# A change to a kernel

A Trainium2 kernel in raw Bass. Each change is traced through the code before it is run; then its result is given, and at the end why.

## The inputs

From the reference program:

~~~python
D_MODEL = 1024
BATCH = 1
SEQ = 256
DEPTH = 2
HEAD_DIM = 64
N_HEADS = D_MODEL // HEAD_DIM
SB_HEADS = N_HEADS // 4
DIL_HEADS = N_HEADS - SB_HEADS
DIL_PATTERNS = ((128, 1), (512, 4), (2048, 16))
DIL_GROUP_HEADS = DIL_HEADS // len(DIL_PATTERNS)
OUT_WIDTH = (SB_HEADS + DIL_GROUP_HEADS) * HEAD_DIM
BLOCK = 128
N_BUCKETS = 32
MAX_DISTANCE = 2048
D_FF = 2816
RWKV_HEAD = 64
RWKV_HEADS = D_MODEL // RWKV_HEAD
D_DECAY_LORA = 64
D_AAA_LORA = 64
D_GATE_LORA = 160
NORM_EPS = 1e-6
GN_EPS = 64e-5
NEG_INF = -1e30
N_EVEN = (DEPTH + 1) // 2
N_ODD = DEPTH // 2
GRID_W = 64
CTX_LEN = 256
Q_BLOCK = 128
ROPE_THETA = 10000.0
EPS = 1e-6
N_MOD = 6
N_BRANCH = 3
CONV_DIM = 512
CONV_WIDTH = 31
MLA_HEADS = 8
MLA_Q_RANK = 384
MLA_KV_RANK = 256
MLA_NOPE = 64
MLA_ROPE = 32
MLA_V = 64
MLA_QK = MLA_NOPE + MLA_ROPE
GQA_HEADS = 8
GQA_KV_HEADS = 2
GQA_HEAD_DIM = 64
GQA_GROUP = GQA_HEADS // GQA_KV_HEADS
FFN_CONV_WIDTH = 3
MLA_SCALE = MLA_QK ** -0.5
def setup_inputs(seed=0):
    out = dict(first_inputs(seed))
    for name, value in second_inputs(seed + 1).items():
        if name != "x":
            out[name + "_2"] = value
    return out
def setup_inputs(seed=0):
    import zlib
    import numpy as np
    out = dict(_drawn_inputs(seed))
    spreads = {}
    factors = {'attn_q_norm': 7.578,
     'attn_k_norm': 7.41,
     'rw_w1': 8.0,
     'rw_w2': 8.0,
     'rw_a1': 3.104,
     'rw_a2': 3.08,
     'rw_kk': 5.546,
     'rw_lnx_g': 2.925,
     'rw_lnx_b': 8.0,
     'ctx_2': 4.494,
     'b_mod_2': 5.698,
     'g_norm1_2': 8.0,
     'g_norm2_2': 3.517,
     'b_gate_2': 8.0,
     'conv_dw_b_2': 8.0,
     'conv_ln_g_2': 8.0,
     'conv_ln_b_2': 8.0,
     'g_q_a_2': 8.0,
     'w_q_b_2': 3.815,
     'g_kv_a_2': 8.0,
     'g_mla_q_2': 8.0,
     'g_mla_k_2': 8.0,
     'g_gqa_q_2': 8.0,
     'g_gqa_k_2': 8.0,
     'ffn_dw_b_2': 8.0}
    for name, (base, spread) in spreads.items():
        noise = np.random.default_rng([zlib.crc32(name.encode()), seed]).standard_normal(out[name].shape)
        drawn = base * np.exp(spread * noise) if base else spread * noise
        out[name] = __import__('jax').numpy.asarray(drawn.astype(out[name].dtype))
    for name, factor in factors.items():
        out[name] = (out[name] * factor).astype(out[name].dtype)
    return out
~~~

## The kernel

This version passes the check below. Parts that the changes do not touch are left out, as marked.

~~~python
from contextlib import ExitStack
import concourse.bass as bass
import concourse.mybir as mybir
import numpy as np
F32 = mybir.dt.float32
F32R = mybir.dt.float32r
BF16 = mybir.dt.bfloat16
ALU = mybir.AluOpType
ACT = mybir.ActivationFunctionType
AX_X = mybir.AxisListType.X
P = 128
D = 1024
# ... lines 13 to 17 left out
FPAIRS = FF // 256
# ... lines 19 to 21 left out
SB_HEADS, DIL_HEADS, GROUP = 4, 12, 4
# ... lines 23 to 25 left out
CONV, TAPS = 512, 31
QR, KVR = 384, 256
MH, NOPE, ROPE, QK = 8, 64, 32, 96
GH, GKV = 8, 2
DEPTH = 2
ROPE_COLS = 2 * P + 4 * S
FTILES = 3 * FPAIRS
MOD_GROUP = 3
MOD_GROUPS = DEPTH * 48 // MOD_GROUP
MOD_FFNS = 4
MOD_ROUNDS = MOD_GROUPS // MOD_FFNS
QUARTERS = 4
RING = 3
BLOCKS = 16
TILE = BLOCKS * P
# ... lines 41 to 46 left out
VCOL = {}
# ... lines 48 to 53 left out
CCOL = {}
# ... lines 55 to 60 left out
def dilated_valid(head, dist):
    group = head // GROUP
# ... lines 63 to 125 left out
SPLIT_AT = 18920
STREAM_H_AT = 29416
ARENA = STREAM_H_AT + KT * S
HALF = TILE // 2
class Link:
    def __init__(self, eng, sem):
        self.eng, self.sem, self.n, self.loop = eng, sem, 0, 0
    def mark(self, ins):
        ins.then_inc(self.sem, 1)
        self.n += 1
    def wait(self):
        self.eng.wait_ge(self.sem, self.loop + self.n)
# ... lines 138 to 142 left out
        self.pe, self.ring, self.loaded, self.freed, self.n = pe, ring, loaded, freed, 0
        self.pending = False
    def take(self, blocks=1):
# ... lines 146 to 157 left out
def build(nc, d, out, ffn_tiles, stream_tiles):
    tiles = d["weights"].shape[0]
    ctx = ExitStack()
    with ctx:
        def sb(name, cols, dt=F32, parts=P):
            return ctx.enter_context(nc.sbuf_tensor(name, [parts, cols], dt))
        def sem(name):
            return ctx.enter_context(nc.semaphore(name))
        ring = ctx.enter_context(nc.sbuf_tensor("ring", [P, RING, TILE], F32))
# ... lines 167 to 169 left out
        half_parts = ctx.enter_context(nc.sbuf_tensor("half_parts", [P, 3, 2, HALF], F32R))
# ... lines 171 to 182 left out
        w_parts = parts("w_parts", SPLIT_AT, 2, 2, TILE)
# ... lines 184 to 251 left out
        mod_w = [carve(4096, MOD_GROUP, D), carve(11752, MOD_GROUP, D)]
        cond_row = [carve(7168, D), carve(17896, D)]
# ... lines 254 to 258 left out
        mod = [vec[:, VCOL["mod"] + 96 * l:VCOL["mod"] + 96 * l + 96].rearrange("p (m c) -> p m c", c=2) for l in range(DEPTH)]
# ... lines 260 to 262 left out
        rope = carve(10472, ROPE_COLS)
# ... lines 264 to 282 left out
        std_m = carve(6264, MH, S)
        prob = carve(5240, 2, 2, 512)
        pT = [carve(7288, 2 * NT, S), glu_gate]
        STREAMS = [dict(i=0, x=cx, cond=1, layer=0, slot=0, rope=False, full=True, ready="c_ready", need=0),
# ... lines 287 to 290 left out
        FULL = {0: 0, 1: 1, 3: 2}
# ... lines 292 to 304 left out
        loaded = [sem(f"tile_loaded{i}") for i in range(RING)]
        mod_in = [sem(f"mod_loaded{i}") for i in range(2)]
        NAMES = """freed const_loaded x_loaded zero_set pe_step act_step dve_step pool_step
            sq_ready ss_ready std_ready h_ready x_ready gate_ready up_ready gate_used act_ready down_done bank_done h_scaled
            mm_ready mm_evac proj_ready bias_in bias_mm bias_row bias_out bias_ready flip_ready flip_used
            v_ready v_evac qk_sq qk_ss qk_std qk_normed sb_z sb_abs sb_log sb_sp sb_cum sb_arg sb_w sb_o merged_ready
# ... lines 311 to 317 stand in the diff
        block = ctx.enter_context(nc.Block())
        @block.sync
        def _(sp):
# ... lines 321 to 323 left out
            for t in range(RING):
                sp.dma_start(ring[:, t, :], d["weights"][t]).then_inc(loaded[t], 16)
            rounds = tiles // RING
            with sp.Fori(1, rounds) as r:
                for t in range(RING):
                    sp.wait_ge(s["freed"], (r - 1) * RING + t + 1)
                    sp.dma_start(ring[:, t, :], d["weights"][bass.ds(r * RING + t, 1)].rearrange("a p n -> (a p) n"))\
                      .then_inc(loaded[t], 16)
            for t in range(rounds * RING, tiles):
                sp.wait_ge(s["freed"], t - RING + 1)
                sp.dma_start(ring[:, t % RING, :], d["weights"][t]).then_inc(loaded[t % RING], 16)
            sp.wait_ge(s["x_ready"], 10 * QUARTERS)
            sp.dma_start(out.rearrange("p (k t) -> p k t", k=KT), x[:]).then_inc(s["out_done"], 16)
            sp.wait_ge(s["out_done"], 16)
        @block.gpsimd
# ... lines 339 to 381 stand in the diff
            pool.dma_start(one_hot, d["one_hot"]).then_inc(s["bias_in"], 16)
            pool.dma_start(dmask, d["dmask"]).then_inc(s["bias_in"], 16)
# ... lines 384 to 387 left out
            pool.dma_start(flipped, bass.AP(scratch, 0, [[1, P], [384, DIL_HEADS], [1, S]])).then_inc(s["bias_ready"], 16)
# ... lines 389 to 394 left out
            for c in range(NT):
                for l in range(6):
                    for b in range(NB):
# ... lines 398 to 401 left out
                        at = CCOL["levels_t"] + l * P
# ... lines 403 to 410 left out
            ffn(3)
            def gated_channels(t):
                edge = TAPS // 2
                pool.wait_ge(s["mm_evac"], t["mm"] + 11)
                link.mark(nc.gpsimd.memset(glu[:, :, 0:edge], 0.0))
# ... lines 416 to 436 stand in the diff
            mm_n = [0]
            def norm(n):
                for k in range(KT):
                    if k % 2 == 0:
                        pe.wait_ge(s["sq_ready"], QUARTERS * n + k // 2 + 1)
# ... lines 442 to 461 left out
            def ffn(n, h_need):
                base, t0, u0 = n * FPAIRS, ffn_tiles[n], n * FTILES
                assert w.n == t0 * BLOCKS
                pe.wait_ge(s["std_ready"], h_need)
# ... lines 466 to 482 stand in the diff
                            if m == k == 0:
# ... lines 484 to 491 stand in the diff
                            if m == 0 and k % 2 == 0:
                                pe.wait_ge(s["h_high"], QUARTERS * n + k // 2 + 1)
# ... lines 494 to 500 stand in the diff
                            if m == 0 and k % 2 == 0:
                                pe.wait_ge(s["h_low"], QUARTERS * n + k // 2 + 1)
# ... lines 503 to 511 stand in the diff
                                                act_parts[:, buf, 0, cols], act_parts[:, buf, 1, cols], False, last and r == 1)
                            if r == m == 0:
                                first.then_inc(s["freed"], 1)
                            if last and r == 1 and m % 2 == 1 and m < KT - 1:
# ... lines 516 to 531 left out
            def attention(h_need):
                pe.wait_ge(s["h_ready"], QUARTERS * h_need)
# ... lines 534 to 594 left out
                def turn(j):
                    pe.wait_ge(s["dl_p"], j + 1)
                    for g in range(3):
                        for c in range(3):
                            cols = slice(c * P, (c + 1) * P)
# ... lines 600 to 766 left out
            halves = [0]
            def split_block():
                opens = w.n % (BLOCKS // 2) == 0
# ... lines 770 to 775 left out
                high, low = [half_parts[:, (halves[0] - 1) % 3, part, b:b + P] for part in range(2)]
# ... lines 777 to 785 left out
            def split_one(blocks):
                pe.wait_ge(s["mm_evac"], mm_n[0] - 3)
                for m in blocks:
                    for k in range(KT):
                        high, low, opens = split_block()
# ... lines 791 to 797 left out
            def split_opening(i):
                for m in range(2):
# ... lines 800 to 802 left out
                    blocks = [split_block() for _ in range(KT)]
# ... lines 804 to 818 left out
            def stream(t):
                i, full, slot = t["i"], t["full"], t["slot"]
                flat = lambda v: v.rearrange("p a b -> p (a b)")
# ... lines 822 to 993 left out
        def _(actv):
# ... lines 995 to 997 left out
            def norm(n, src, need):
                count = need[1]
                for p in range(QUARTERS):
                    if need[0] in (s["x_ready"], s["c_ready"]):
                        actv.wait_ge(need[0], QUARTERS * (count - 1) + p + 1)
# ... lines 1003 to 1006 left out
                a(std[:, 0, 0:S], ps[:, 4, 0:S], ACT.Sqrt, bias=NORM_EPS, scale=1.0 / D).then_inc(s["std_ready"], 1)
            def shifted_high(n, l, cond, at, high, ready):
                for q in range(QUARTERS):
                    actv.wait_ge(s["h_scaled"], QUARTERS * (n - 6) + q + 1)
                    for k in (2 * q, 2 * q + 1):
                        ins = a(high[:, k, :], h[:, k, :], ACT.Identity, bias=mod[l][:, at + k, cond:cond + 1])
                    ins.then_inc(s[ready], 1)
            def splitter(n):
                t0 = ffn_tiles[n]
                def high(t, i=0):
                    at, to = (t0 + t) % RING, (t0 + t) % 2
# ... lines 1018 to 1024 stand in the diff
                    high(0)
                def begin(h_need):
                    for q in range(QUARTERS):
                        actv.wait_ge(s["h_ready"], QUARTERS * (h_need - 1) + q + 1)
                        a(h_parts[:, 0, 2 * q:2 * q + 2, :], h[:, 2 * q:2 * q + 2, :], ACT.Copy).then_inc(s["h_high"], 1)
                    high(1)
                return high, high_first, begin
            def ffn(n, h_need):
                base = n * FPAIRS
                high, _, begin = splitter(n)
                def step(j, buf, i, t, tiles=3, first=False):
                    actv.wait_ge(s["gate_ready"], base + j + 1)
                    if not first:
                        actv.wait_ge(s["act_ready"], base + j - 1)
                    a(silu_g[:, buf, :], ps[:, 2 * buf, :], ACT.Silu).then_inc(s["gate_used"], 1)
                    for k in range(tiles):
                        high(t + k, i)
                begin(h_need)
                step(0, 0, 0, 2, tiles=2, first=True)
                actv.wait_ge(s["cond_in"], 32 * (n + 1))
                a(cond_row[0], cond_row[0], ACT.Silu)
                a(cond_row[1], cond_row[1], ACT.Silu).then_inc(s["cond_ready"], 1)
                step(1, 1, 0, 4, first=True)
                with actv.Fori(1, (FPAIRS - 1) // 2) as i:
                    for half in range(2):
                        step(2 * i + half, half, i, 1 + 3 * half)
                step(FPAIRS - 1, 0, 0, FTILES - 2, tiles=2)
# ... lines 1052 to 1166 left out
            def conv_ffn(n, t):
                base, at = n * FPAIRS, (n - 4) * FPAIRS
                high, _, _ = splitter(n)
                def step(j, buf, i, t, first=False):
                    def side_out(side, need, done):
                        actv.wait_ge(s[need], base + j + 1)
                        a(gp[buf][:, 2 * side:2 * side + 2, 1:S + 1], ps[:, 2 * buf + side, :].rearrange("p (m t) -> p m t", m=2),
                          ACT.Copy).then_inc(s[done], 1)
# ... lines 1175 to 1182 stand in the diff
                    a(silu_g[:, buf, :], tc[buf][:, 0:2, :].rearrange("p m t -> p (m t)"), ACT.Silu).then_inc(s["silu_ready"], 1)
# ... lines 1184 to 1191 stand in the diff
                high(6)
                with actv.Fori(1, (FPAIRS - 1) // 2) as i:
                    for half in range(2):
                        step(2 * i + half, half, i, 1 + 3 * half)
                        high(2 + 3 * half, i)
                        high(3 + 3 * half, i)
                step(FPAIRS - 1, 0, 0, FTILES - 2)
                high(FTILES - 1)
            halves = [0]
            def high_halves(t, upto):
                while halves[0] < t["half"] + upto:
                    u = halves[0]
                    tile, half = divmod(t["halves"][u - t["half"]], 2)
                    tile += stream_tiles[t["i"]]
                    actv.wait_ge(loaded[tile % RING], 16 * (tile // RING + 1))
                    if u >= 3:
                        actv.wait_ge(s["half_used"], u - 1)
                    a(half_parts[:, u % 3, 0, :], ring[:, tile % RING, half * HALF:(half + 1) * HALF], ACT.Copy).then_inc(s["half_high"], 1)
                    halves[0] += 1
# ... lines 1211 to 1214 left out
            def stream(t):
# ... lines 1216 to 1244 left out
                evac(k_g[:, slot:slot + S], cols=slice(0, S), fold=0, square=sq_g[:, 4, :], squared="in_sq")
                ahead(t)
                actv.wait_ge(s["mm_ready"], mm_n[0] + 1)
                a(v_g[:, slot // P:slot // P + NT, :], ps[:, mm_n[0] % 4, :].rearrange("p (m t) -> p m t", m=2)[:, :, 0:P], ACT.Copy)\
                    .then_inc(s["mm_evac"], 1)
                mm_n[0] += 1
                if full:
                    evac(glu_gate[:, 0:2, :], ACT.Sigmoid)
                    evac(glu_gate[:, 2:4, :], ACT.Sigmoid)
                actv.wait_ge(s["in_ss"], i + 1)
                root = lambda dst, src, n: a(dst, src, ACT.Sqrt, bias=NORM_EPS, scale=1.0 / n)
                root(stds[:, 0, :], ps[:, 4, 0:S], KVR)
                if full:
                    root(stds[:, 1, :], ps[:, 4, S:2 * S], QR)
                    root(stds[:, 2:6, :].rearrange("p m t -> p (m t)"), ps[:, 5:7, :].rearrange("p b t -> p (b t)"), HD)
                root(stds[:, 6, :], ps[:, 7, 0:S], HD).then_inc(s["in_std"], 1)
                if full:
                    evac(glu[:, 0:2, TAPS // 2:TAPS // 2 + S])
# ... lines 1263 to 1272 left out
                def merge_gates(first, count):
                    for m in range(2 * first, 2 * (first + count)):
                        evac(gates[:, m, :], ACT.Sigmoid, bias=V("b_gate", 24 * l + m), cols=slice((m % 2) * S, (m % 2 + 1) * S), fold=0,
                             last=m % 2 == 1)
                std_flat, sums = std_m[0:QK].rearrange("p m t -> p (m t)"), ps[0:QK, 4:8, :].rearrange("p b t -> p (b t)")
                if full:
# ... lines 1279 to 1281 left out
                    actv.wait_ge(s["in_normed"], 2 * i + 2)
                    root(std_flat, sums, QK).then_inc(s["mq_std"], 1)
                actv.wait_ge(s["mm_evac"], mm_n[0] if not full else mm_n[0] - 2)
                a(sq[0:QK], k_m[0:QK, :, slot:slot + S], ACT.Square).then_inc(s["mk_sq"], 1)
# ... lines 1286 to 1288 left out
                else:
                    actv.wait_ge(s["in_normed"], 2 * i + 2)
# ... lines 1291 to 1315 left out
                actv.wait_ge(s["glu_ss"], n + 1)
                root(std[:, 0, 0:S], ps[:, 5, 0:S], CONV).then_inc(s["glu_std"], 1)
                actv.wait_ge(s["glu_norm"], n + 1)
                for k in range(4):
                    ins = a(conv[:, k, :], conv[:, k, :], ACT.Silu, bias=V("conv_ln_b", 4 * l + k))
                ins.then_inc(s["glu_out"], 1)
# ... lines 1322 to 1336 left out
            high_first(2, s["freed"], ffn_tiles[2] - 1)
            norm(3, x[:], (s["x_ready"], 3))
            ffn(2, 4)
            norm(4, x[:], (s["x_ready"], 4))
            rwkv()
            high_first(3, s["y_ready"], 4)
            norm(5, x[:], (s["x_ready"], 5))
            ffn(3, 6)
# ... lines 1345 to 1352 stand in the diff
        def _(dve):
            link = Link(dve, s["dve_step"])
            tt, ts, stt = nc.vector.tensor_tensor, nc.vector.tensor_scalar, nc.vector.scalar_tensor_tensor
# ... lines 1356 to 1362 left out
            def splitter(n):
                t0, u0 = ffn_tiles[n], n * FTILES
                def minus(out, whole, high):
# ... lines 1366 to 1373 stand in the diff
                        dve.wait_ge(s["h_high"], QUARTERS * n + q + 1)
                        minus(h_parts[:, 1, ks, :], h[:, ks, :], h_parts[:, 0, ks, :]).then_inc(s["h_low"], 1)
                    low(1)
                def activation(j, buf, gate, up, first):
                    whole = act[:, buf].rearrange("p r t -> p (r t)")
# ... lines 1379 to 1382 left out
                    minus(act_parts[:, buf, 1, :], whole, act_parts[:, buf, 0, :]).then_inc(s["act_ready"], 1)
# ... lines 1384 to 1386 left out
            def shifted_low(l, cond, at, high, low, need, count, ready):
                for q in range(QUARTERS):
                    dve.wait_ge(s[need], QUARTERS * count + q + 1)
# ... lines 1390 to 1393 left out
            def ffn(n, then=None):
                base = n * FPAIRS
                low, begin, activation = splitter(n)
                def modulate_tile(i, half, q):
                    if q == 0:
                        dve.wait_ge(mod_in[half], 16 * (n * MOD_ROUNDS // 2 + i))
                        if half == 1:
                            dve.wait_ge(s["mod_used"], n * MOD_ROUNDS + 2 * i - 1)
                    for c, into in enumerate((mod_prod[:, q, :], mod_w[half][:, q, :])):
                        at = MOD_GROUP * half + q
                        ins = nc.vector.tensor_tensor_reduce(into, mod_w[half][:, q, :], cond_row[c], 1.0, 0.0, ALU.mult, ALU.add,
                                                             mod_part[:, at, c:c + 1])
# ... lines 1406 to 1424 stand in the diff
                dve.wait_ge(s["cond_ready"], n + 1)
                rounds, before = (FPAIRS - 1) // 2 - 1, link.n
                with dve.Fori(1, rounds + 1) as i:
# ... lines 1428 to 1430 left out
                    dve.wait_ge(s["mod_used"], n * MOD_ROUNDS + 2 * i)
                    at = VCOL["mod"] + 4 * MOD_GROUP * (n * MOD_ROUNDS // 2 + i - 1)
                    sums = vec[:, bass.ds(at, 4 * MOD_GROUP)]
                    tt(sums, sums, mod_part.rearrange("p m c -> p (m c)"), ALU.add).then_inc(s["mod_done"], 1)
                    dve.wait_ge(s["mod_done"], n * MOD_ROUNDS // 2 + i)
# ... lines 1436 to 1440 left out
                for b in range(4):
# ... lines 1442 to 1446 left out
                    stt(out=xb, in0=ps[:, 4 + b, :], scalar=0.5, in1=xb, op0=ALU.mult, op1=ALU.add).then_inc(s["x_ready"], 1)
            def add_projection(n):
                for p in range(4):
                    dve.wait_ge(s["proj_ready"], 4 * n + p + 1)
                    xb = x[:, 2 * p:2 * p + 2, :].rearrange("p m t -> p (m t)")
                    tt(xb, xb, ps[:, p, :], ALU.add).then_inc(s["x_ready"], 1)
# ... lines 1453 to 1456 left out
            def attention(mm0):
                keep = sbc[:, 0:SBW]
                neg = sbc[:, SBW:2 * SBW]
                flat = lambda v: v.rearrange("p a b -> p (a b)")
# ... lines 1461 to 1508 left out
            def rwkv(mm0):
                flat = lambda v: v.rearrange("p a b -> p (a b)")
# ... lines 1511 to 1630 left out
            def conv_ffn(n, t):
                base, at, l = n * FPAIRS, (n - 4) * FPAIRS, t["layer"]
                xb, cond = t["x"], t["cond"]
# ... lines 1634 to 1636 left out
                low, _, activation = splitter(n)
                def step(j, buf, i, t, first=False):
                    def taps(side):
                        for tap, q in [(tap, 2 * side + m) for tap in range(3) for m in range(2)]:
                            f = (22 if q < 2 else 0) + 2 * j + q % 2
                            src = gp[buf][:, q, tap:tap + S]
                            if tap == 0:
                                link.mark(ts(tc[buf][:, q, :], src, col(f + w_at), col(f + b_at), ALU.mult, ALU.add))
                                continue
                            dve.wait_ge(link.sem, link.loop + link.n - 1 + (q % 2 if tap == 2 else 0))
                            ins = stt(out=tc[buf][:, q, :], in0=src, scalar=col(f + w_at + 44 * tap), in1=tc[buf][:, q, :],
                                      op0=ALU.mult, op1=ALU.add)
                            if tap == 1:
                                link.mark(ins)
                            else:
# ... lines 1652 to 1662 stand in the diff
                    if t + 2 < FTILES:
                        low(t + 2, i)
                shifted_low(l, cond, 24, h_parts[:, 0], h_parts[:, 1], "h_high", n, "h_low")
                low(1)
                step(0, 0, 0, 1, first=True)
                step(1, 1, 0, 4, first=True)
                rounds, before = (FPAIRS - 1) // 2 - 1, link.n
                with dve.Fori(1, rounds + 1) as i:
                    link.loop = (i - 1) * 20
                    for half in range(2):
                        step(2 * i + half, half, i, 1 + 3 * half)
# ... lines 1674 to 1679 stand in the diff
                    elif m % 2 == 0:
                        dve.wait_ge(s["bank_done"], 3 * n + m // 2 + 1)
                    ins = stt(out=xb[:, m, :], in0=ps[:, 4 + m // 2, (m % 2) * S:(m % 2 + 1) * S], scalar=mod[l][:, 40 + m, cond:cond + 1],
# ... lines 1683 to 1701 stand in the diff
                    ins = scale(kva[:, k, :], V("g_kv_a", 2 * l + k), stds[:, 0, :])
                ins.then_inc(s["in_normed"], 1)
                gqa = stds[:, 2 if full else 6:7, :]
                link(nc.vector.reciprocal(flat(gqa), flat(gqa)))
                if full:
# ... lines 1707 to 1714 stand in the diff
                                link.mark(ts(conv[:, b, :], src, wt, V("conv_b", 4 * l + b), ALU.mult, ALU.add))
                                continue
                            dve.wait_ge(link.sem, link.n - len(blocks) + 1 + (blocks.index(b) if tap == TAPS - 1 else 0))
                            ins = stt(out=conv[:, b, :], in0=src, scalar=wt, in1=conv[:, b, :], op0=ALU.mult, op1=ALU.add)
                            if tap == TAPS - 1:
                                ins.then_inc(s["glu_in"], 1)
                            else:
                                link.mark(ins)
# ... lines 1723 to 1737 stand in the diff
                if t["rope"]:
                    over = lambda v, parts, n: v[0:parts].unsqueeze(1).broadcast_to((parts, n, S))
# ... lines 1740 to 1765 stand in the diff
                    if j >= 2:
                        dve.wait_ge(s["at_e"], base + j - 1)
                    link(nc.vector.tensor_reduce(nmax[:, j % 2, :], ps[:, 2 * (j % 2):2 * (j % 2) + 2, 0:keys], AX_X, ALU.max))
                    ts(nmax[:, j % 2, :], nmax[:, j % 2, :], -(QK ** -0.5 if j < MH else HD ** -0.5), None, ALU.mult).then_inc(s["at_max"], 1)
                row_max(0)
                for j in range(HEADS):
# ... lines 1772 to 1778 left out
                    if j in (MH, HEADS - 1):
                        dve.wait_ge(s["at_o"], base + (MH if j == MH else HEADS))
                        nc.vector.tensor_copy(flat(o_m if j == MH else o_g), ps[:, 6:8, :].rearrange("p b t -> p (b t)")).then_inc(s["at_out"], 1)
                dve.wait_ge(s["glu_sum"], n + 1)
                for b in range(4):
                    link.mark(stt(out=conv[:, b, :], in0=ps[:, 4, 0:S], scalar=-1.0 / CONV, in1=conv[:, b, :], op0=ALU.mult, op1=ALU.add))
                link.wait()
                tt(flat(sq[:, 0:4, :]), flat(conv), flat(conv), ALU.mult).then_inc(s["glu_sq"], 1)
                for at_b, b in enumerate((1, 2, 0)):
                    for p in range(4):
                        at = mm + 33 + 4 * at_b + p
                        dve.wait_ge(s["mm_ready"], at + 1)
                        g, o = flat(gates[:, 8 * b + 2 * p:8 * b + 2 * p + 2, :]), flat(branches[:, 2 * p:2 * p + 2, :])
                        if at_b == 0:
                            tt(o, ps[:, at % 4, :], g, ALU.mult).then_inc(s["mm_evac"], 1)
                            continue
                        tt(g, ps[:, at % 4, :], g, ALU.mult).then_inc(s["mm_evac"], 1)
                        dve.wait_ge(s["mm_evac"], at + 1)
                        if at_b == 2:
                            link.wait()
                        link.mark(tt(o, o, g, ALU.add))
                    if at_b == 0:
                        dve.wait_ge(s["glu_std"], n + 1)
# ... lines 1802 to 1804 left out
                        ins.then_inc(s["glu_norm"], 1)
                link.wait()
# ... lines 1807 to 1824 left out
            ffn(1, then=lambda: first_low(2))
            norm(3, x, lambda k: V("ffn_norm", 2 * KT + k))
            ffn(2)
# ... lines 1828 to 1834 stand in the diff
                    open_stream(t)
                stream(t, t["mm"])
def blocks_of(m, by="m"):
# ... lines 1838 to 1851 left out
def stream_blocks(a, l, full):
    cuts, at = {}, 0
# ... lines 1854 to 1873 left out
def pack_weights(a):
    out, ffn_tiles, stream_tiles = [], [], []
    def at_ffn():
        ffn_tiles.append(sum(len(b) for b in out) // BLOCKS)
    def ffn(l, i):
        at_ffn()
        return ffn_blocks(a["ffn_w_gate"][l, i], a["ffn_w_up"][l, i], a["ffn_w_down"][l, i])
# ... lines 1881 to 1892 left out
    for l, full in ((0, True), (0, True), (1, False), (1, True)):
        stream_tiles.append(sum(len(b) for b in out) // BLOCKS)
# ... lines 1895 to 1922 left out
def kernel(**inputs):
# ... lines 1924 to 1928 left out
    weights, ffn_tiles, stream_tiles = pack_weights(a)
# ... lines 1930 to 1940 left out
~~~

## The check

Each version is built for the chip and then run in the instruction-level simulator with its race detector on. The run must end, and the outputs must be finite and agree with the reference within bounds. A version can fail by a data race, a semaphore race, a deadlock, NaN or inf, wrong values, a read of memory that it has not written, or a refusal by the build. The simulator fills memory that was never written with NaN and refuses most reads of bytes that still belong to an earlier tile. The race detector takes semaphore waits and drains, with what follows from them, as order. Queue order serves between TensorE's matmuls and transposes, except in the row-tile case below; on another engine it does not order a compute instruction's write after an earlier compute instruction's read, whatever the distance. It also counts as data races, when nothing orders them, two engines on one PSUM bank and 32-partition quadrant, reads included; two matmuls from different row tiles of one tiling mode into one bank and quadrant; and two Pool instructions in which different Q7 cores both read or both write the same 16 partitions, the cores being counted from each operand's start partition. A wait on an engine's compute instruction covers its earlier compute instructions. Most reads of SBUF or PSUM bytes last written under another tensor's name are refused, padding included.

## Change 1, to the kernel above

~~~diff
--- before.py
+++ after.py
@@ -311,7 +311,7 @@
             dl_s dl_max dl_e dl_p dl_t dl_pt dl_o out_done
             mix_ready rw_pow rw_decay rw_sq rw_ss rw_sqrt rw_rk rw_bs rw_scaled rw_turn rw_turned rwA rwA_evac am_ready inv_B inv_Bs inv_C inv_T
             rw_kr_scaled rw_v_turned gn_mean gn_normed gn_affine y_ready rw_x rw_xs rw_u rw_us rw_y rw_s rw_ys rw_s0 gn_sum gn_sq gn_ss gn_std
-            ctx_in c_ready cond_in cond_ready mod_used mod_done w_high w_low_front w_low_back h_high h_low half_high half_low half_used stream_h_high stream_h_low up_used conv_done silu_ready in_sq in_ss in_std in_normed glu_gated glu_in glu_sum glu_sq glu_ss glu_std glu_norm glu_out
+            ctx_in c_ready cond_in cond_ready mod_used mod_done w_high w_low h_high h_low half_high half_low half_used stream_h_high stream_h_low up_used conv_done silu_ready in_sq in_ss in_std in_normed glu_gated glu_in glu_sum glu_sq glu_ss glu_std glu_norm glu_out
             mq_sq mq_ss mq_std mq_normed mk_sq mk_ss mk_std mk_normed rot_m_done rot_used roped at_s at_max at_e at_p at_t at_pt at_o at_out""".split()
         sems = {n: sem(n) for n in NAMES}
         s = sems
@@ -339,43 +339,18 @@
         def _(pool):
             nc.gpsimd.memset(zero_row[:], 0.0).then_inc(s["zero_set"], 1)
             def ffn(n):
-                t0, u0 = ffn_tiles[n], n * FTILES
-                def low(t, i=0):
-                    at = (t0 + t) % RING
-                    pool.wait_ge(s["w_high"], 2 * (u0 + t) + 1 + 12 * i)
-                    nc.gpsimd.tensor_tensor(w_parts[:, (t0 + t) % 2, 1, TILE // 2:], ring[:, at, TILE // 2:], w_parts[:, (t0 + t) % 2, 0, TILE // 2:],
-                                            ALU.subtract).then_inc(s["w_low_back"], 1)
-                def load_group(g):
-                    b = g % 2 if isinstance(g, int) else None
-                    pool.dma_start(mod_w[b].rearrange("p n k -> p (n k)"), d["mod_weights"][n * MOD_ROUNDS + g]).then_inc(mod_in[b], 16)
-                def round_of_tiles(i, last=False):
-                    for half in range(2):
-                        for t in range(3):
-                            low(8 + 3 * half + t, i)
-                        if n < MOD_FFNS and not last:
-                            pool.wait_ge(s["mod_used"], n * MOD_ROUNDS + 2 * i + half + 1)
-                            group = n * MOD_ROUNDS + 2 * i + half + 2
-                            pool.dma_start(mod_w[half].rearrange("p n k -> p (n k)"),
-                                           d["mod_weights"][bass.ds(group, 1)].rearrange("a p n -> (a p) n")).then_inc(mod_in[half], 16)
-                low(0)
                 if n == MOD_FFNS - 1:
                     pool.wait_ge(s["x_ready"], 5 * QUARTERS)
                     pool.dma_start(cx.rearrange("p k t -> p (k t)"), d["ctx"]).then_inc(s["ctx_in"], 16)
                     pool.dma_start(rope, d["rope"]).then_inc(s["ctx_in"], 16)
-                if n < MOD_FFNS:
-                    if n:
-                        pool.wait_ge(s["x_ready"], (0, 2, 3, 5)[n] * QUARTERS)
-                    for c in range(2):
-                        pool.dma_start(cond_row[c], d["cond"][:, c * D:(c + 1) * D].broadcast_to((P, D))).then_inc(s["cond_in"], 16)
-                    for g in range(2):
-                        load_group(g)
-                for t in range(1, 8):
-                    low(t)
-                rounds = (FTILES - 9) // 6
-                with pool.Fori(0, rounds - 1) as i:
-                    round_of_tiles(i)
-                round_of_tiles(rounds - 1, last=True)
-                low(FTILES - 1)
+                if n:
+                    pool.wait_ge(s["x_ready"], (0, 2, 3, 5)[n] * QUARTERS)
+                for c in range(2):
+                    pool.dma_start(cond_row[c], d["cond"][:, c * D:(c + 1) * D].broadcast_to((P, D))).then_inc(s["cond_in"], 16)
+                for g in range(MOD_ROUNDS):
+                    if g >= 2:
+                        pool.wait_ge(s["mod_used"], n * MOD_ROUNDS + g - 1)
+                    pool.dma_start(mod_w[g % 2].rearrange("p n k -> p (n k)"), d["mod_weights"][n * MOD_ROUNDS + g]).then_inc(mod_in[g % 2], 16)
             ffn(0)
             pool.wait_ge(s["x_ready"], QUARTERS)
             pool.dma_start(rel, d["rel_bias"]).then_inc(s["bias_in"], 16)
@@ -416,21 +391,9 @@
                 link.mark(nc.gpsimd.memset(glu[:, :, edge + S:S + 2 * edge], 0.0))
                 link.wait()
                 nc.gpsimd.tensor_tensor(glu[:, :, edge:edge + S], glu[:, :, edge:edge + S], glu_gate, ALU.mult).then_inc(s["glu_gated"], 1)
-            def low_halves(t, which):
-                for v in which:
-                    tile, half = divmod(t["halves"][v], 2)
-                    u = t["half"] + v
-                    pool.wait_ge(s["half_high"], u + 1)
-                    nc.gpsimd.tensor_tensor(half_parts[:, u % 3, 1, :], ring[:, (stream_tiles[t["i"]] + tile) % RING, half * HALF:(half + 1) * HALF],
-                                            half_parts[:, u % 3, 0, :], ALU.subtract).then_inc(s["half_low"], 1)
             for t in STREAMS:
                 if t["full"]:
-                    low_halves(t, range(20))
                     gated_channels(t)
-                    low_halves(t, range(20, 44))
-                    ffn(4 + FULL[t["i"]])
-                else:
-                    low_halves(t, range(5))
         @block.tensor
         def _(pe):
             w = Weights(pe, ring, loaded, s["freed"])
@@ -466,17 +429,16 @@
                 pe.wait_ge(s["zero_set"], 1)
                 for bank in range(4, 8):
                     pe.matmul(ps[:, bank, :], zero_row[:, 0:P], zero_row[:], start=True, stop=False, skip_group_check=True)
-                def arrived(t, i):
-                    pe.wait_ge(s["w_low_front"], u0 + t + 1 + 6 * i)
-                    pe.wait_ge(s["w_low_back"], u0 + t + 1 + 6 * i)
+                def arrived(t, i, half):
+                    pe.wait_ge(s["w_low"], 2 * (u0 + t) + half + 1 + 12 * i)
                 def product(t, b, into, high, low, start, stop):
                     wh, wl = [w_parts[:, (t0 + t) % 2, part, b * P:(b + 1) * P] for part in range(2)]
                     first = pe.matmul(into, wh, high, start=start, stop=False, skip_group_check=True)
                     pe.matmul(into, wh, low, start=False, stop=False, skip_group_check=True)
                     return first, pe.matmul(into, wl, high, start=False, stop=stop, skip_group_check=True)
                 def project(t, i, bank):
-                    arrived(t, i)
                     for m in range(2):
+                        arrived(t, i, m)
                         for k in range(KT):
                             first, mm = product(t, m * KT + k, ps[:, bank, m * S:(m + 1) * S], h_parts[:, 0, k, :], h_parts[:, 1, k, :],
                                                 k == 0, k == KT - 1)
@@ -484,8 +446,8 @@
                                 first.then_inc(s["freed"], 1)
                     return mm
                 def first_gate():
-                    pe.wait_ge(s["w_high"], 2 * u0 + 2)
                     for m in range(2):
+                        pe.wait_ge(s["w_high"], 2 * u0 + m + 1)
                         into = ps[:, 0, m * S:(m + 1) * S]
                         part = lambda which, k: w_parts[:, t0 % 2, which, (m * KT + k) * P:(m * KT + k + 1) * P]
                         for k in range(KT):
@@ -494,7 +456,7 @@
                             mm = pe.matmul(into, part(0, k), h_parts[:, 0, k, :], start=(k == 0), stop=False, skip_group_check=True)
                             if m == k == 0 and t0:
                                 mm.then_inc(s["freed"], 1)
-                        arrived(0, 0)
+                        arrived(0, 0, m)
                         for k in range(KT):
                             pe.matmul(into, part(1, k), h_parts[:, 0, k, :], start=False, stop=False, skip_group_check=True)
                         for k in range(KT):
@@ -503,9 +465,9 @@
                             mm = pe.matmul(into, part(0, k), h_parts[:, 1, k, :], start=False, stop=(k == KT - 1), skip_group_check=True)
                     return mm
                 def down(t, i, buf, j, last=False):
-                    arrived(t, i)
                     pe.wait_ge(s["act_ready"], base + j + 1)
                     for r in range(2):
+                        arrived(t, i, r)
                         cols = slice(r * S, (r + 1) * S)
                         for m in range(KT):
                             first, mm = product(t, r * KT + m, ps[:, 4 + m // 2, (m % 2) * S:(m % 2 + 1) * S],
@@ -1018,7 +980,7 @@
                     actv.wait_ge(loaded[at], 16 * ((t0 + t) // RING + 1) + 16 * (6 // RING) * i)
                     if t >= 2:
                         actv.wait_ge(s["freed"], t0 + t - 1 + 6 * i)
-                    for cols in (slice(TILE // 2, TILE), slice(0, TILE // 2)):
+                    for cols in (slice(0, TILE // 2), slice(TILE // 2, TILE)):
                         a(w_parts[:, to, 0, cols], ring[:, at, cols], ACT.Copy).then_inc(s["w_high"], 1)
                 def high_first(sem, count):
                     actv.wait_ge(sem, count)
@@ -1175,8 +1137,7 @@
                     if not first:
                         actv.wait_ge(s["conv_done"], 4 * (at + j - 1))
                     side_out(0, "gate_ready", "gate_used")
-                    if t is not None:
-                        high(t, i)
+                    high(t, i)
                     actv.wait_ge(s["conv_done"], 4 * (at + j) + 2)
                     if not first:
                         actv.wait_ge(s["act_ready"], base + j - 1)
@@ -1184,8 +1145,7 @@
                     side_out(1, "up_ready", "up_used")
                 shifted_high(NORMS[t["i"]] + 1, t["layer"], t["cond"], 24, h_parts[:, 0], "h_high")
                 high(1)
-                step(0, 0, 0, None, first=True)
-                high(2)
+                step(0, 0, 0, 2, first=True)
                 high(3)
                 step(1, 1, 0, 4, first=True)
                 high(5)
@@ -1345,8 +1305,8 @@
             for t in STREAMS:
                 if t["i"] in (0, 1, 2):
                     actv.wait_ge(*((s["x_ready"], 6 * QUARTERS), (s["c_ready"], 2 * QUARTERS), (s["x_ready"], 8 * QUARTERS))[t["i"]])
+                high_halves(t, 2)
                 norm(NORMS[t["i"]], t["x"], (s[t["ready"]], t["need"]) if t["need"] else (s["ctx_in"], 32))
-                high_halves(t, 2)
                 shifted_high(NORMS[t["i"]], t["layer"], t["cond"], 0, stream_high, "stream_h_high")
                 stream(t)
         @block.vector
@@ -1366,8 +1326,10 @@
                     return stt(out=out, in0=whole, scalar=1.0, in1=high, op0=ALU.mult, op1=ALU.subtract)
                 def low(t, i=0):
                     at, to = (t0 + t) % RING, (t0 + t) % 2
-                    dve.wait_ge(s["w_high"], 2 * (u0 + t) + 2 + 12 * i)
-                    minus(w_parts[:, to, 1, 0:TILE // 2], ring[:, at, 0:TILE // 2], w_parts[:, to, 0, 0:TILE // 2]).then_inc(s["w_low_front"], 1)
+                    for half in range(2):
+                        cols = slice(half * TILE // 2, (half + 1) * TILE // 2)
+                        dve.wait_ge(s["w_high"], 2 * (u0 + t) + half + 1 + 12 * i)
+                        minus(w_parts[:, to, 1, cols], ring[:, at, cols], w_parts[:, to, 0, cols]).then_inc(s["w_low"], 1)
                 def begin():
                     for q in range(QUARTERS):
                         ks = slice(2 * q, 2 * q + 2)
@@ -1406,19 +1368,21 @@
                     if q == MOD_GROUP - 1:
                         ins.then_inc(s["mod_used"], 1)
                 def step(j, buf, i, t, first=False, mod=False):
+                    opens = first and t == 1
                     if mod:
                         modulate_tile(i, buf, 0)
-                    if not first or t > 1:
-                        low(t, i)
+                    low(2 if opens else t, i)
                     dve.wait_ge(s["gate_used"], base + j + 1)
                     dve.wait_ge(s["up_ready"], base + j + 1)
                     activation(j, buf, silu_g[:, buf, :], ps[:, 2 * buf + 1, :], first)
-                    low(t + 1, i)
+                    if not opens:
+                        low(t + 1, i)
                     if mod:
                         modulate_tile(i, buf, 1)
-                        modulate_tile(i, buf, 2)
                     if t + 2 < FTILES:
                         low(t + 2, i)
+                    if mod:
+                        modulate_tile(i, buf, 2)
                 begin()
                 step(0, 0, 0, 1, first=True)
                 step(1, 1, 0, 4, first=True)
@@ -1652,11 +1616,12 @@
                                 ins.then_inc(s["conv_done"], 1)
                     dve.wait_ge(s["gate_used"], base + j + 1)
                     taps(0)
-                    if not first or t > 1:
-                        low(t, i)
+                    opens = first and t == 1
+                    low(2 if opens else t, i)
                     dve.wait_ge(s["up_used"], at + j + 1)
                     taps(1)
-                    low(t + 1, i)
+                    if not opens:
+                        low(t + 1, i)
                     dve.wait_ge(s["silu_ready"], at + j + 1)
                     dve.wait_ge(s["conv_done"], 4 * (at + j) + 4)
                     activation(j, buf, silu_g[:, buf, :], tc[buf][:, 2:4, :].rearrange("p r t -> p (r t)"), first)
@@ -1674,6 +1639,8 @@
                 link.loop = 0
                 link.n = before + 20 * rounds
                 step(FPAIRS - 1, 0, 0, FTILES - 2)
+                if t["i"] < 3:
+                    lows(STREAMS[t["i"] + 1], 2)
                 for m in range(KT):
                     if m == KT - 2:
                         dve.wait_ge(s["down_done"], base + FPAIRS)
@@ -1683,19 +1650,29 @@
                               in1=xb[:, m, :], op0=ALU.mult, op1=ALU.add)
                     if m % 2 == 1:
                         ins.then_inc(s[t["ready"]], 1)
+            halves = [0]
+            def lows(t, upto):
+                while halves[0] < t["half"] + upto:
+                    u = halves[0]
+                    tile, half = divmod(t["halves"][u - t["half"]], 2)
+                    dve.wait_ge(s["half_high"], u + 1)
+                    stt(out=half_parts[:, u % 3, 1, :], in0=ring[:, (stream_tiles[t["i"]] + tile) % RING, half * HALF:(half + 1) * HALF], scalar=1.0,
+                        in1=half_parts[:, u % 3, 0, :], op0=ALU.mult, op1=ALU.subtract).then_inc(s["half_low"], 1)
+                    halves[0] += 1
             def open_stream(t):
                 mod_norm(NORMS[t["i"]], t["x"], "g_norm1", t["layer"], t["cond"], 0)
                 shifted_low(t["layer"], t["cond"], 0, stream_high, stream_low, "stream_h_high", t["i"], "stream_h_low")
             def stream(t, mm):
                 i, full, slot, l = t["i"], t["full"], t["slot"], t["layer"]
                 flat = lambda v: v.rearrange("p a b -> p (a b)")
-                last = 7 if full else 4
                 key = k_g[:, slot:slot + S]
+                lows(t, 19 if full else 5)
                 dve.wait_ge(s["in_std"], i + 1)
                 scale = lambda v, g, r: stt(out=v, in0=v, scalar=g, in1=r, op0=ALU.mult, op1=ALU.mult)
                 low_rank = stds[:, 0:2 if full else 1, :]
                 link(nc.vector.reciprocal(flat(low_rank), flat(low_rank)))
                 if full:
+                    lows(t, 20)
                     for k in range(3):
                         scale(qa[:, k, :], V("g_q_a", 3 * l + k), stds[:, 1, :])
                 for k in range(2):
@@ -1707,8 +1684,8 @@
                     scale(flat(q_g), V("g_gqa_q", l), flat(stds[:, 2:6, :]))
                 scale(key, V("g_gqa_k", l), stds[:, 6, :]).then_inc(s["in_normed"], 1)
                 qf, kf = flat(q_m[0:QK]), k_m[0:QK, :, slot:slot + S]
-                def depthwise_conv(blocks):
-                    for tap in range(TAPS):
+                def depthwise_conv(blocks, taps=range(TAPS)):
+                    for tap in taps:
                         for b in blocks:
                             wt, src = V("conv_w", (TAPS * l + tap) * 4 + b), glu[:, b, tap:tap + S]
                             if tap == 0:
@@ -1723,15 +1700,26 @@
                 if full:
                     n = FULL[i]
                     dve.wait_ge(s["glu_gated"], n + 1)
-                    depthwise_conv((0, 1, 2))
+                    for part, upto in ((range(10), 22), (range(10, 18), 23), (range(18, 25), 24), (range(25, TAPS), 25)):
+                        depthwise_conv((0, 1, 2), part)
+                        lows(t, upto)
                     dve.wait_ge(s["mq_std"], n + 1)
                     dve.wait_ge(s["mm_evac"], mm + 15)
-                    link(nc.vector.reciprocal(flat(std_m[0:QK]), flat(std_m[0:QK])))
+                    for c in range(4):
+                        link.mark(nc.vector.reciprocal(flat(std_m[0:QK, 2 * c:2 * c + 2]), flat(std_m[0:QK, 2 * c:2 * c + 2])))
+                        if c < 3:
+                            lows(t, 26 + c)
+                    link.wait()
                     scale(qf, V("g_mla_q", l)[0:QK], flat(std_m[0:QK])).then_inc(s["mq_normed"], 1)
                 dve.wait_ge(s["mk_std"], i + 1)
                 if not full:
+                    lows(STREAMS[i + 1], 2)
                     open_stream(STREAMS[i + 1])
-                link(nc.vector.reciprocal(flat(std_m[0:QK]), flat(std_m[0:QK])))
+                for c in range(4):
+                    link.mark(nc.vector.reciprocal(flat(std_m[0:QK, 2 * c:2 * c + 2]), flat(std_m[0:QK, 2 * c:2 * c + 2])))
+                    if full:
+                        lows(t, 29 + c)
+                link.wait()
                 scale(kf, V("g_mla_k", l)[0:QK], std_m[0:QK]).then_inc(s["mk_normed"], 1)
                 if not full:
                     return
@@ -1740,26 +1728,40 @@
                     fold = lambda v: v.rearrange("p b (m t) -> p (b m) t", m=2)
                     dve.wait_ge(s["rot_m_done"], 3 * l + 1)
                     tt(sq[0:QK], fold(ps[0:QK, 4:8, :]), over(sin_m, QK, MH), ALU.mult).then_inc(s["rot_used"], 1)
+                    lows(t, 33)
                     link(tt(q_m[0:QK], q_m[0:QK], over(cos_m, QK, MH), ALU.mult))
+                    lows(t, 34)
                     dve.wait_ge(s["rot_used"], 2 * l + 1)
                     link(tt(qf, qf, flat(sq[0:QK]), ALU.add))
-                    depthwise_conv((3,))
+                    lows(t, 35)
+                    depthwise_conv((3,), range(7))
+                    lows(t, 36)
+                    depthwise_conv((3,), range(7, TAPS))
                     dve.wait_ge(s["rot_m_done"], 3 * l + 2)
                     tt(sq[0:QK], fold(ps[0:QK, 4:8, :]), over(sin_m, QK, MH), ALU.mult).then_inc(s["rot_used"], 1)
+                    lows(t, 37)
                     dve.wait_ge(s["mk_normed"], i + 1)
                     link(tt(kf, kf, over(cos_m, QK, MH), ALU.mult))
+                    lows(t, 38)
                     dve.wait_ge(s["rot_used"], 2 * l + 2)
                     tt(kf, kf, sq[0:QK], ALU.add)
+                    lows(t, 40)
                     dve.wait_ge(s["rot_m_done"], 3 * l + 3)
                     link.mark(tt(sq_g[:, 0:4, :], fold(ps[:, 4:6, :]), over(sin_g, P, 4), ALU.mult))
+                    lows(t, 41)
                     link.mark(tt(sq_g[:, 4, :], ps[:, 6, 0:S], sin_g, ALU.mult))
                     link.mark(tt(q_g, q_g, over(cos_g, P, 4), ALU.mult))
+                    lows(t, 42)
                     link(tt(key, key, cos_g, ALU.mult))
                     tt(flat(q_g), flat(q_g), flat(sq_g[:, 0:4, :]), ALU.add)
                     tt(key, key, sq_g[:, 4, :], ALU.add)
+                    lows(t, 44)
+                else:
+                    for c in range(8):
+                        depthwise_conv((3,), range(4 * c, min(4 * c + 4, TAPS)))
+                        lows(t, 33 + c)
+                    lows(t, 44)
                 nc.vector.memset(rden, 0.0).then_inc(s["roped"], 1)
-                if not t["rope"]:
-                    depthwise_conv((3,))
                 keys, base = slot + S, HEADS * n
                 def row_max(j):
                     dve.wait_ge(s["at_s"], base + j + 1)
@@ -1828,7 +1830,7 @@
             norm(4, x, lambda k: V("mix_norm", KT + k))
             rwkv(8)
             norm(5, x, lambda k: V("ffn_norm", 3 * KT + k))
-            ffn(3)
+            ffn(3, then=lambda: lows(STREAMS[0], 2))
             dve.wait_ge(s["ctx_in"], 32)
             for t in STREAMS:
                 if t["i"] < 3:
~~~

### Trace

**1. The diff, hunk by hunk.**
- NAMES: `w_low_front` and `w_low_back` become one `w_low`.
- Pool `ffn`: the weight subtractions go. Only the `cx`, `rope`, `cond_row` and `mod_w` loads remain, the last with semaphores `mod_in` and `mod_used`.
- Pool streams: `low_halves` and `ffn(4 + ...)` go, and `gated_channels` remains.
- PE: `arrived` takes a half and waits `2 * (u0 + t) + half + 1 + 12 * i`. `first_gate` waits for `w_high` per half.
- ACT `high`: the front half is copied first.
- ACT `conv_ffn`: the first step now performs `high(2)` between its two side copies.
- ACT stream loop: `high_halves(t, 2)` moves ahead of `norm`, after the explicit wait.
- DVE `low`: both halves, two increments of `w_low`. In `step` and `conv_ffn`, `low(2)` moves earlier, and `modulate_tile(.., 2)` follows `low(t + 2)`.
- DVE `conv_ffn`: `lows(STREAMS[i + 1], 2)` before the final residual update.
- DVE `lows`: new writer of `half_parts[:, u % 3, 1, :]`, incrementing `half_low`. It is called throughout `stream`, and `ffn(3)` receives it as `then`. The convolution and reciprocals are cut into pieces.

**2. Half order in FFN tiles.** ACT's first `w_high` increment for tile t is now columns 0 to TILE/2, value 2(u0+t)+1. DVE half 0 waits for that value and half 1 for 2(u0+t)+2. PE block `m * KT + k` with m=0 lies in blocks 0..7, the front half, and `arrived(t, i, 0)` waits for 2(u0+t)+1. Six tiles per round give 12 increments, matching `12 * i`. The values agree.

**3. Is a ring tile freed before its second half is subtracted?** `freed` rises at `m == k == 0`, when only half 0 has arrived. In `first_gate` the increment is guarded by `and t0`, so tile 0 adds nothing. Tile 1's first matmul brings `freed` to 1, so the increment at tile T reports tile T-1 done. Sync reloads the slot of tile T-3 at `freed >= T-2`, which is the start of tile T-2. PE's half 1 of tile T-3 had waited for its `w_low`. ACT's `freed >= t0 + t - 1` likewise means tile t-2 is finished. The suspicion closes on that guard.

**4. DVE tile order.** FPAIRS is 2816/256 = 11 and FTILES is 33. `begin` ends with `low(1)`. Step 0 with t=1 does `low(2)`, skips `t + 1`, then does `low(3)`. Step 1 does 4, 5, 6. Loop i=1 does 7..12 and i=4 does 25..30. The last step does 31 and 32, with 33 excluded. Each tile appears once. `low(0)` sits in lines left out, but the old `w_low_front` count needed it from DVE too.

Does the earlier `low(2)` block step 0? ACT performs `high(2)` after `gate_ready` and `freed >= t0 + 1`, which is PE starting tile 1. That needs only `low(1)`, already done. In `conv_ffn`, `high(2)` follows `side_out(0, ...)`, and DVE's `taps(0)` precedes `low(2)`. ACT then waits for `conv_done` +2, which `taps(0)` supplies. No cycle there.

**5. Pool modulation loads.** MOD_ROUNDS is 8. Group g=2 waits for `mod_used >= 8n + 1`, the end of the first use of `mod_w[0]`. Group 7 waits for 8n+6, the last earlier use of `mod_w[1]`. Each `mod_in` receives 4 increments of 16 per FFN, matching DVE's `16 * (n * MOD_ROUNDS // 2 + i)` for i=1..4. Moving the third modulation after `low(t + 2)` only delays `mod_used`, and no PE wait on it is printed. For n=1..3 the `x_ready` waits of 8, 12 and 20 remain ahead of the overwrites.

**6. `half_parts` slots.** ACT writes the high part of half u after `half_used >= u - 1`. DVE writes the low part of the same slot after `half_high >= u + 1`, so it inherits that order. The DVE operands are in SBUF, and the operation has the form already used by `minus`. The slot itself is safe. What remains is whether each DVE wait can be met.

**7. Can `lows` at the end of stream 0's `conv_ffn` be met?** DVE runs:
`step(FPAIRS - 1, 0, 0, FTILES - 2)`, then
`if t["i"] < 3: lows(STREAMS[t["i"] + 1], 2)`, then
`for m in range(KT): ... ins.then_inc(s[t["ready"]], 1)` on odd m.

For i=0 the call waits for `half_high` to cover half 0 of stream 1. The four `c_ready` increments of this FFN come after it in DVE program order, so they are not issued while that wait stands.

The producer on ACT is:
`actv.wait_ge(*(..., (s["c_ready"], 2 * QUARTERS), ...)[t["i"]])` for i=1, then `high_halves(t, 2)`.
The wait needs `c_ready >= 8`.

**8. How large can `c_ready` be at that point?** The output DMA waits for `x_ready` 10 * QUARTERS. Before the streams, x receives ffn 0, attention, ffn 1, ffn 2, rwkv and ffn 3, six groups of four. That matches stream 0's wait for 6 * QUARTERS. Streams 1 and 3 supply the other four groups, two each: one after the merge and one after the FFN. Stream 2's wait for 8 * QUARTERS agrees. Stream 0, also full, therefore gives `c_ready` 4 at its merge and 4 at its FFN end. At the `lows` call the value is 4, and 8 needs the increments behind that call.

**9. Could ACT have copied those halves earlier?** The body of `ahead` is left out. Stream 1's tiles lie behind stream 0's FFN tiles in the weight stream, though. Their arrival in a three-slot ring needs `freed` from that FFN's late tiles. ACT's `conv_ffn` issues the highs that PE needs to get there, and it ends with `high(FTILES - 1)` with no `high_halves` in it. The first `high_halves` after it is the one behind the `c_ready` wait. So DVE waits for `half_high`, ACT waits for `c_ready`, and the missing `c_ready` increments are queued on DVE behind its wait. The cycle is closed on every schedule. Moving `high_halves` ahead of `norm` does not help, because the explicit wait still stands in front of it.

**10. Remaining places.** Stream 1 has the same shape: `lows(STREAMS[2], 2)` precedes the last four `x_ready` increments, and ACT waits for `x_ready >= 32` before stream 2's highs. In `ffn(3, then=...)` ACT waits for `x_ready >= 24` before stream 0's highs. Whether `then` runs before the four increments is in lines left out, so an earlier stall of the same kind is possible there. The `lows(t, 19)` and `lows(t, 20)` placement around `in_std` depends on PE lines left out. Cutting the tap range keeps each tap's marks in order. Pool's gating still waits for `mm_evac` at `t["mm"] + 11`.

**11. Weighing.** The slot, ring and tile counts close, and no race shows before the streams. The certain fault is the DVE and ACT cycle at the end of stream 0's FFN, or the same kind of cycle already at the end of `ffn(3)`. The forecast is a deadlock.

Verdict before the run: it deadlocks (chance of passing: 3 in 100).

### Result

The version deadlocked.

~~~text
DeadlockException: Deadlock detected!
simulate(): machine quiescent with 53 timeline(s) still parked — deadlock:
  core 0 I-11392: parked on SemWait { wait: SyncWait { sync_type: semaphore, id: 117, ant_name: Some("x_ready"), wait_mode: sem_ge_imm, wait_value: Some(24), wait_reg: None }, receive_overhead_ns: 4 }
  core 0 I-14442: parked on SemWait { wait: SyncWait { sync_type: semaphore, id: 204, ant_name: Some("half_high"), wait_mode: sem_ge_imm, wait_value: Some(1), wait_reg: None }, receive_overhead_ns: 7 }
  core 0 I-18061: parked on SemWait { wait: SyncWait { sync_type: semaphore, id: 105, ant_name: Some("freed"), wait_mode: sem_ge_reg, wait_value: None, wait_reg: Some("SP_tmp_72") }, receive_overhead_ns: 0 }
  core 0 I-310: parked on SemWait { wait: SyncWait { sync_type: semaphore, id: 126, ant_name: Some("mm_evac"), wait_mode: sem_ge_imm, wait_value: Some(46), wait_reg: None }, receive_overhead_ns: 35 }
[cut]
~~~

## Trying a fix

Step 10 found this stall: the parked `x_ready` wait for 24 is the ACT wait before stream 0's `high_halves`, and `half_high` 1 is DVE's `lows(STREAMS[0], 2)` inside `ffn(3)`. Moving `high_halves` above that wait also cures steps 7 and 10's later cycles. The message is cut.

~~~diff
--- before.py
+++ after.py
@@ -1304,7 +1304,7 @@
             ffn(3, 6)
             for t in STREAMS:
+                high_halves(t, 2)
                 if t["i"] in (0, 1, 2):
                     actv.wait_ge(*((s["x_ready"], 6 * QUARTERS), (s["c_ready"], 2 * QUARTERS), (s["x_ready"], 8 * QUARTERS))[t["i"]])
-                high_halves(t, 2)
                 norm(NORMS[t["i"]], t["x"], (s[t["ready"]], t["need"]) if t["need"] else (s["ctx_in"], 32))
                 shifted_high(NORMS[t["i"]], t["layer"], t["cond"], 0, stream_high, "stream_h_high")
~~~

The two early copies touch only `ring` and `half_parts`, which `loaded` and `half_used` guard, so the residual waits need not stand before them. They still precede `norm`. The ring tile needs only `freed` from the FFN's late tiles, whose highs and lows are already issued. The count of two copies fits `half_used >= u - 1`. The main risk is a later stall among the many `lows` calls against the left-out `ahead` and PE lines. Chance of passing: 82 in 100.

The patched version passed the check.

The run confirms that moving `high_halves(t, 2)` above the wait ends the stall; the patched version was not run on a chip. The patch cures the fault, adds no wait and gives up no part of the change. The forecast says `half_used` guards the early copies, but `if u >= 3` skips that wait for stream 0's halves 0 and 1, whose slots are fresh. Its fit of `half_used >= u - 1` guessed at left-out PE lines.

## Why change 1 failed

The deciding rule comes from the code: an engine runs its own program in order, so an increment placed behind a wait that is never met never comes. The call site of `then` is left out, but the stall shows that at least the last of the increments that ACT needs sits behind it.

Before the change, ACT also had its wait ahead of `high_halves`. That was safe because Pool made the low halves, and DVE had no `half_high` wait before its `x_ready` increments.

A chip would hang too: the Trainium skill's page on debugging hangs names unsatisfiable semaphore waits as a cause.

The trace in hindsight. The forecast of a deadlock was right. Steps 7 to 9 found the mechanism, and step 10 named the site that the run hit.

Step 11 called the fault certain at one of two sites, the end of stream 0's FFN or already the end of `ffn(3)`. The run stopped at the second.

Step 10 left the place of `then` open, as it rests on left-out lines. The result settles that it precedes at least the last increment.

The cycles named for streams 0 and 1 were never reached by the failing run. The patched version lacks them, since the same moved line serves every stream.

The doubt over `lows(t, 19)` and `lows(t, 20)` rested on left-out lines. The patched version leaves both calls as they were and passes, so they cause no stall there.

To carry over. When work moves to another engine and adds a wait there, list the increments queued behind that wait and check that the producer does not wait for one of them, directly or through another engine, before it signals. Start with the earliest call, including one handed over as a callback.
